# A change to a kernel

A Trainium2 kernel in raw Bass. Each change is traced through the code before it is run; then its result is given, and at the end why.

## The inputs

From the reference program:

~~~python
D_MODEL = 1024
BATCH = 1
SEQ = 256
DEPTH = 1
D_MIX = D_MODEL
ATTN_WIDTH = D_MIX // 2
N_DIFF_HEADS = 4
DIFF_HEAD_DIM = ATTN_WIDTH // (2 * N_DIFF_HEADS)
DIFF_V_DIM = 2 * DIFF_HEAD_DIM
ATTN_QK = N_DIFF_HEADS * 2 * DIFF_HEAD_DIM
POOL_WIDTH = D_MIX - ATTN_WIDTH
POOL_WINDOWS = (2, 4, 8, 16)
N_POOL_GROUPS = len(POOL_WINDOWS)
POOL_GROUP_DIM = POOL_WIDTH // N_POOL_GROUPS
D_IN_PROJ = 2 * ATTN_QK + ATTN_WIDTH + POOL_WIDTH
ROPE_THETA = 500000.0
ROPE_DIM = DIFF_HEAD_DIM // 4
Q_BLOCK = 128
N_EXPERTS = 32
TOP_K = 4
D_EXPERT = D_MODEL
SWIGLU_LIMIT = 7.0
SWIGLU_ALPHA = 1.702
MOE_BLOCK = 128
PLE_DIM = 256
EPS = 1e-6
N_Q_HEADS = 8
N_KV_HEADS = 2
GROUP = N_Q_HEADS // N_KV_HEADS
HEAD_DIM = 64
ROT_DIM = HEAD_DIM // 4
WINDOW = 128
ATTN_BLOCK = 128
ATTN_WIDTH_2 = N_Q_HEADS * HEAD_DIM
KV_WIDTH = N_KV_HEADS * HEAD_DIM
HGRN_HEADS = 4
HGRN_KEY_DIM = 128
HGRN_VAL_DIM = 128
HGRN_KEY_WIDTH = HGRN_HEADS * HGRN_KEY_DIM
HGRN_WIDTH = HGRN_HEADS * HGRN_VAL_DIM
def setup_inputs(seed=0):
    out = dict(first_inputs(seed))
    for name, value in second_inputs(seed + 1).items():
        if name != "x":
            out[name + "_2"] = value
    return out
def setup_inputs(seed=0):
    import zlib
    import numpy as np
    out = dict(_drawn_inputs(seed))
    spreads = {}
    factors = {'lam_k2': 5.372,
     'b_gate': 3.732,
     'b_up': 8.0,
     'b_down': 6.212,
     'ple_gate_norm': 6.747,
     'ple_post_norm': 5.24,
     'norm1_w_2': 4.134,
     'q_norm_w_2': 8.0,
     'k_norm_w_2': 7.299,
     'attn_sinks_2': 200.0,
     'hgrn_lower_bounds_2': 2.836,
     'hgrn_norm_w_2': 20.326,
     'b_router_group_2': 64.0,
     'b_router_expert_2': 64.0,
     'norm2_w_2': 8.0,
     'w_router_group_2': 3.638,
     'w_router_expert_2': 3.527,
     'w_gate_experts_2': 3.305,
     'w_up_experts_2': 3.115,
     'w_down_experts_2': 3.111}
    for name, (base, spread) in spreads.items():
        noise = np.random.default_rng([zlib.crc32(name.encode()), seed]).standard_normal(out[name].shape)
        drawn = base * np.exp(spread * noise) if base else spread * noise
        out[name] = __import__('jax').numpy.asarray(drawn.astype(out[name].dtype))
    for name, factor in factors.items():
        out[name] = (out[name] * factor).astype(out[name].dtype)
    return out
~~~

## The kernel

This version passes the check below. Parts that the changes do not touch are left out, as marked.

~~~python
import math
from contextlib import ExitStack
import numpy as np
import concourse.bass as bass
from concourse import mybir
# ... lines 6 to 11 stand in the diff
P = 128
T = 256
TT = T // P
D = 1024
DC = D // P
EPS = 1e-6
NEG = -1.0e30
E = 32
CAP, CAP2 = 64, 32
CAPS = (CAP, CAP2)
ROUNDS = (T // CAP, T // CAP2)
# ... lines 23 to 29 left out
A_NORM, F_NORM, G_NORM, N1_NORM, N2_NORM = range(5)
NORM_NTH = (1, 5, 6, 8, 11)
QK_NTH, SUB_NTH, EMB_NTH, QK2_NTH, HG_NTH = (2, 3), 4, 7, 9, 10
Q, K, U, V = range(4)
def two_blocks(nc, w, out):
    ctx = ExitStack()
    sems = {}
    def sem(name):
        if name not in sems:
            sems[name] = ctx.enter_context(nc.semaphore(name))
        return sems[name]
    def sb(name, shape, dt=F32):
        return ctx.enter_context(nc.sbuf_tensor(name, shape, dt))
    with ctx:
        ring = sb("ring", [P, SLOTS, SLOT])
        h = sb("h", [P, TT, D])
        xs = sb("xs", [P, TT, D])
        xT = sb("xT", [P, DC, T])
        Z = sb("Z", [P, TT, 4864])
        scr = sb("scr", [P, 9216])
        ps = ctx.enter_context(nc.psum_tensor("ps", [P, 8, 512], F32))
        ident = sb("ident", [P, P])
        zeros = sb("zeros", [P, P])
        ones = sb("ones", [P, P])
        mask_own = sb("mask_own", [P, 2 * P])
        mask_win = sb("mask_win", [P, 2 * P])
        tri = sb("tri", [P, P])
        pair = sb("pair", [P, LEVELS - 1, P // 2])
        iota = sb("iota", [P, CAP])
        sel = sb("sel", [P, E + 1])
# ... lines 60 to 65 stand in the diff
        ang = sb("ang", [P, 4, 8])
        red = sb("red", [P, 2, 4, 8])
        trig = sb("trig", [P, 2, 4, 8])
        qkw = sb("qkw", [P, 2, 64])
        qkw2 = sb("qkw2", [P, 2, 64])
        lams = sb("lams", [P, 4, 64])
        subln = sb("subln", [P, P])
        brt = sb("brt", [P, E])
        brt2 = sb("brt2", [P, 36])
# ... lines 75 to 80 left out
        def bank(k):
            return ps[:, k, :]
        ss, ms, rt, rstd = (st[:, 2 * k:2 * k + 2] for k in range(4))
# ... lines 84 to 95 left out
        post = Z[:, 1, 3840:4864]
        bias_gu = Z[:, 0, 0:512]
# ... lines 98 to 104 stand in the diff
        top = moe[:, 1128:1144].rearrange("p (a k) -> p a k", a=TT)
        few = moe[:, 1144:1256]
        one_hot = moe[:, 1256:1384].rearrange("p (a s) -> p a s", a=TT)
        gated = moe[:, 1384:1640].rearrange("p (a n) -> p a n", a=TT)
        back = moe[:, 1640:1896]
# ... lines 110 to 113 left out
        gates_T = moe[0:E, 3496:3496 + T]
        rows = (scr[:, 1024:1536], moe[:, 3432:3688])
        def cols(name, lo, n):
            src = w[name][0].rearrange("(p c) n -> p c n", p=P)
            return src[:, :, lo:lo + n], src.shape[1], n
        PARTS = (K, Q, U, V)
# ... lines 120 to 135 left out
        HC = (4, 2)
# ... lines 137 to 140 left out
        TOPK = (4, 2)
        NR = (32, 36)
        def expert_loads(k, e, s0):
            def src(name, text, **sizes):
# ... lines 145 to 215 left out
        def _(sp):
# ... lines 217 to 219 left out
            for s, (src, c, n) in enumerate(front):
                sp.dma_start(slot(s, c, n), src).then_inc(full[s], 16)
            n_late = [0]
            def late(dst, src):
                n_late[0] += 1
                sp.dma_start(dst, src, allow_slow_non_contiguous=src.shape[-1] * src.ap[-1][0] != src.shape[-1])\
# ... lines 226 to 231 stand in the diff
            late(brt2[:, 0:4], w["b_router_group_2"][0].partition_broadcast(P))
            late(brt2[:, 4:36], w["b_router_expert_2"][0].partition_broadcast(P))
            late(post, w["ple_post_norm"][0].partition_broadcast(P))
            late(sinks[:, :], w["attn_sinks_2"][0].partition_broadcast(P))
            late(lbc[:, :, :], w["hgrn_lower_bounds_2"].rearrange("l (h p) -> p l h", p=P))
            late(hnorm[:, :], w["hgrn_norm_w_2"][0].partition_broadcast(P))
            assert n_late[0] == N_LATE
            def experts(k, first):
                for u in range(PAIR[k]):
                    for s, dst, src in expert_loads(k, u, PER[k] * u):
                        first(s)
                        sp.dma_start(dst, src).then_inc(full[s], 16)
                with sp.Fori(1, E // PAIR[k]) as n:
                    for u in range(PAIR[k]):
                        for s, dst, src in expert_loads(k, n * PAIR[k] + u, PER[k] * u):
                            sp.wait_ge(free[s], n + FREE0[k][s])
                            sp.dma_start(dst, src).then_inc(full[s], 16)
                sp.wait_ge(sem("list"), k + 1)
                n = sp.value_load(lst[0:1, 0:1], min_val=0, max_val=NLIST)
                with sp.If(n > 0):
                    with sp.Fori(0, n) as i:
                        e = sp.value_load(lst[0:1, ds(i + 1, 1)], min_val=0, max_val=E - 1)
                        seen = [0] * SLOTS
                        for s, dst, src in expert_loads(k, e, 0):
# ... lines 256 to 259 left out
                            sp.dma_start(dst, src).then_inc(sem(f"over_full{k}_{s}"), 16)
# ... lines 261 to 268 left out
                    sp.wait_ge(sem("dense2"), middle[i - SLOTS][1])
                sp.dma_start(slot(s, c, n), src).then_inc(full[s], 16)
            last_use = [max(x[1] for x in middle[s::SLOTS]) for s in range(SLOTS)]
            experts(1, lambda s: sp.wait_ge(sem("dense2"), last_use[s]))
# ... lines 273 to 277 left out
        def _(pool):
            done = [0]
            def step(ins):
                ins.then_inc(sem("pool_chain"), 1)
                done[0] += 1
                pool.wait_ge(sem("pool_chain"), done[0])
# ... lines 284 to 288 left out
                               pattern=[[-1, P]], channel_multiplier=1).then_inc(sem("ident"), 1)
# ... lines 290 to 316 left out
            for s in range(2):
                v = poolM[:, s, :, s * P:(s + 1) * P]
                step(pool.tensor_tensor(v, v, ident[:, None, :].broadcast_to([P, 4, P]), ALU.subtract))
            pool.wait_ge(sem("ident"), 1)
            step(pool.tensor_tensor(sel[:, 0:E], ident[:, 0:E], ident[:, E:2 * E], ALU.add))
# ... lines 322 to 331 stand in the diff
                             (bias_gu[3 * E:4 * E, :], w["b_up"][0][:, 512:1024]),
                             (bias_dn, w["b_down"][0])):
                pool.dma_start(dst, src).then_inc(sem("router_loaded"), 16)
            pool.dma_start(p_tok, w["p"][0, 0].rearrange("(a p) n -> p a n", p=P)).then_inc(sem("p_loaded"), 16)
            step(pool.memset(pair[:, :, :], 1.0))
            for level in range(LEVELS - 1):
                n = 2 ** level
                v = pair[:, level, :].rearrange("p (b j) -> p b j", j=n)
                select(v, ALU.is_ge, 0.0, 0, [[-2 * n, P // 2 // n], [0, n]], 1)
# ... lines 341 to 348 stand in the diff
            def load(dst, src, name="small_loaded"):
                act.dma_start(dst, src, allow_slow_non_contiguous=src.shape[-1] * src.ap[-1][0] != src.shape[-1]).then_inc(sem(name), 16)
            def norm(k, ready):
                for a in range(TT):
                    ready(a)
                    act.activation(xs[:, a, :], h[:, a, :], ACT.Square,
                                   accum_out=ss[:, a:a + 1]).then_inc(sem("norm_sumsq"), 1)
                act.wait_ge(sem("mean_sq"), NORM_NTH[k])
                act.activation(rt, ms, ACT.Sqrt).then_inc(sem("root"), 1)
            norm(A_NORM, lambda a: act.wait_ge(sem(f"x_loaded{a}"), 16))
            for k, name in enumerate(("positions", "positions_2")):
# ... lines 360 to 372 left out
            def leave_z(j):
                part, a = PARTS[j // 2], j % 2
                act.wait_ge(sem("proj"), j + 1)
                act.wait_ge(sem("rstd"), 1)
# ... lines 377 to 380 left out
                act.activation(Z[:, a, lo:lo + 512], bank(j % 2), ACT.Identity, scale=rstd[:, a:a + 1]).then_inc(sem("z_copied"), 1)
            for j in range(2):
                leave_z(j)
            act.wait_ge(sem("mean_sq"), QK_NTH[0])
            act.activation(qrt[:, 16:32], qms[:, 16:32], ACT.Sqrt).then_inc(sem("root"), 1)
# ... lines 386 to 389 left out
            act.wait_ge(sem("mean_sq"), QK_NTH[1])
            act.activation(qrt[:, 0:16], qms[:, 0:16], ACT.Sqrt).then_inc(sem("root"), 1)
# ... lines 392 to 398 left out
            for g in range(2):
                act.copy(poolT[:, 2 * g:2 * g + 2, :], bank(2 + g).rearrange("p (g t) -> p g t", g=2)).then_inc(sem("pool_copied"), 1)
# ... lines 401 to 417 left out
            act.copy(wT[:, 4:8, :], bank(7).rearrange("p (g q) -> p g q", g=4)).then_inc(sem("w_copied_act"), 1)
            act.wait_ge(sem("mean_sq"), SUB_NTH)
            act.activation(qrt[:, 0:8], qms[:, 0:8], ACT.Sqrt).then_inc(sem("root"), 1)
            act.wait_ge(sem("mix_turned"), TT + 2)
# ... lines 422 to 427 stand in the diff
                        act.activation(few[:, 100 + 4 * a:104 + 4 * a], logit[:, a, 0:4], ACT.Exp, bias=few[:, 8 + a:9 + a],
                                       accum_out=few[:, 12 + a:13 + a]).then_inc(sem("group_exp"), 1)
                act.wait_ge(sem("top"), k + 1)
# ... lines 431 to 433 left out
                if k == 0:
                    act.wait_ge(sem("gates_turned"), 1)
                    act.copy(gates_T, bank(7)[0:E, 0:T]).then_inc(sem("gates_copied"), 1)
# ... lines 437 to 443 left out
                def leave_back(q, p):
                    after(act, k, q, "pe", "back", p)
                    act.copy(back, bank(7)[:, 0:T]).then_inc(done_by(q, "act", "back"), 1)
                def leave_hid(q, p):
                    after(act, k, q, "pe", "hid", p)
                    lo, n = ((T, T), (0, P))[k]
                    act.copy(hid[:, lo:lo + n], bank(7)[:, T:T + n]).then_inc(done_by(q, "act", "hid"), 1)
                def leave_y(q, p, n, s0):
                    stage(act, k, q, n, s0, "down")
                    act.copy(y[:, 0:(512, 256)[k]], bank((7, 5)[k])[:, 0:(512, 256)[k]]).then_inc(done_by(q, "act", "y"), 1)
                def leave_rows(q, p):
                    after(act, k, q, "pe", "gathered", p)
                    act.copy(rows[k], bank(6)[:, 0:(512, 256)[k]]).then_inc(done_by(q, "act", "rows"), 1)
# ... lines 457 to 489 left out
            experts(0, lambda a: act.wait_ge(sem("residual"), 3 + a))
# ... lines 491 to 494 left out
                act.wait_ge(sem("dense2"), 2 + 2 * a)
                act.activation(junk2[:, a, :], ps[:, 2 * a:2 * a + 2, :].rearrange("p b n -> p (b n)"), ACT.Square,
                               accum_out=ss[:, a:a + 1]).then_inc(sem("emb_sumsq"), 1)
            act.wait_ge(sem("mean_sq"), EMB_NTH)
            act.activation(rt, ms, ACT.Sqrt).then_inc(sem("root"), 1)
            for b in range(4):
                n, a = b // 2, b % 2
                act.wait_ge(sem("dense2"), 5 + b)
                act.activation(xs[:, a, 512 * n:512 * (n + 1)], bank(4 + b), ACT.Sigmoid).then_inc(sem("ple_gate"), 1)
            norm(N1_NORM, lambda a: act.wait_ge(sem("embedded"), a + 1))
            def leave(i):
                act.wait_ge(sem("dense2"), 9 + i)
                b, a = bank(i % 2), i % 2
                if i < 2:
                    ins = act.copy(Z[:, a, 0:512].rearrange("p (i j d) -> p j i d", i=4, j=2),
                                   b.rearrange("p (j i d) -> p j i d", j=2, i=4))
                elif i < 4:
                    ins = act.copy(Z[:, a, 512:768], b[:, 0:256])
                elif i < 6:
                    ins = act.copy(hq[:, 512 * a:512 * (a + 1)], b)
                elif i < 8:
                    ins = act.activation(fg[:, 512 * a:512 * (a + 1)], b, ACT.Sigmoid)
                elif i < 12:
                    lo = 768 + 512 * ((i - 8) // 2)
                    ins = act.copy(Z[:, a, lo:lo + 512], b)
                else:
                    lo = 1792 + 512 * ((i - 12) // 2)
                    ins = act.activation(Z[:, a, lo:lo + 512], b, ACT.Sigmoid)
# ... lines 523 to 525 left out
            act.wait_ge(sem("mean_sq"), QK2_NTH)
            act.activation(qrt[:, 0:20], qms[:, 0:20], ACT.Sqrt).then_inc(sem("root"), 1)
# ... lines 528 to 552 left out
            act.wait_ge(sem("mean_sq"), HG_NTH)
            act.activation(qrt[:, 0:8], qms[:, 0:8], ACT.Sqrt).then_inc(sem("root"), 1)
# ... lines 555 to 558 left out
            experts(1, lambda a: act.wait_ge(sem("residual"), 7 + a))
        @block.vector
        def _(dve):
            done = [0]
            def step(ins):
                ins.then_inc(sem("dve_chain"), 1)
                done[0] += 1
                dve.wait_ge(sem("dve_chain"), done[0])
            tt, ts, stt = dve.tensor_tensor, dve.tensor_scalar, dve.scalar_tensor_tensor
            def norm(k):
                dve.wait_ge(sem("norm_sumsq"), 2 * (k + 1))
                ts(ms, ss, 1.0 / D, EPS, ALU.mult, ALU.add).then_inc(sem("mean_sq"), 1)
                dve.wait_ge(sem("root"), NORM_NTH[k])
                step(dve.reciprocal(rstd, rt))
                for a in range(TT):
                    ts(xs[:, a, :], h[:, a, :], rstd[:, a:a + 1], None, ALU.mult).then_inc(sem("norm_xs"), 1)
                for b in range(4):
                    a, half = b // 2, b % 2
                    dve.wait_ge(sem("norm_turned"), 4 * k + b + 1)
                    tt(xT[:, 4 * half:4 * half + 4, a * P:(a + 1) * P], bank(b).rearrange("p (c t) -> p c t", c=4),
                       gcol[:, k, 4 * half:4 * half + 4, None].broadcast_to([P, 4, P]), ALU.mult)\
                        .then_inc(sem("norm_xT"), 1)
# ... lines 581 to 583 left out
                ts(qms[:, 0:ngroup], qss[:, 0:ngroup], 1.0 / width, EPS, ALU.mult, ALU.add).then_inc(sem("mean_sq"), 1)
                dve.wait_ge(sem("root"), nth)
# ... lines 586 to 600 left out
                dve.wait_ge(sem("norm_turned"), b + 1)
                tt(xT[:, 4 * half:4 * half + 4, a * P:(a + 1) * P], bank(4 + b).rearrange("p (c t) -> p c t", c=4),
                   gcol[:, A_NORM, 4 * half:4 * half + 4, None].broadcast_to([P, 4, P]), ALU.mult)\
                    .then_inc(sem("norm_xT"), 1)
            dve.wait_ge(sem("norm_sumsq"), 2)
            ts(ms, ss, 1.0 / D, EPS, ALU.mult, ALU.add).then_inc(sem("mean_sq"), 1)
            dve.wait_ge(sem("root"), NORM_NTH[A_NORM])
            dve.reciprocal(rstd, rt).then_inc(sem("rstd"), 1)
# ... lines 609 to 635 left out
                ts(means_qk[:, part], sums_qk[:, part], 1.0 / 64, EPS, ALU.mult, ALU.add).then_inc(sem("mean_sq"), 1)
                dve.wait_ge(sem("root"), nth)
# ... lines 638 to 672 left out
            for a in range(TT):
                dve.wait_ge(sem("pool_y"), a + 1)
                tt(xs[:, a, 512:1024], bank(4 + a), pscale, ALU.mult).then_inc(sem("mix_ready"), 1)
# ... lines 676 to 689 left out
            step(tt(o, o, qrs[:, 0:8, None].broadcast_to([P, 8, P]), ALU.mult))
            for a in range(TT):
                tt(xs[:, a, 0:512].rearrange("p (g d) -> p g d", d=P), o[:, 4 * a:4 * a + 4, :],
                   subln[:, None, :].broadcast_to([P, 4, P]), ALU.mult).then_inc(sem("mix_ready"), 1)
# ... lines 694 to 739 stand in the diff
                    dve.wait_ge(sem("group_exp"), TT)
                    step(tt(few[:, 2:4], few[:, 2:4], few[:, 12:14], ALU.mult))
                step(dve.reciprocal(few[:, 6:8], few[:, 2:4]))
                tt(gat[:, :, :], gat[:, :, :], few[:, 6:8, None].broadcast_to([P, TT, E]), ALU.mult)\
                    .then_inc(sem("gates"), 1)
                dve.wait_ge(sem("ranks"), k + 1)
# ... lines 746 to 756 stand in the diff
                        dve.tensor_copy(pick_bias, sel[:, ds(e, 1)].broadcast_to([P, CAP])).then_inc(done_by(q, "dve", "bias"), 1)
                def gather(q, p):
                    after(dve, k, q, "pe", "turned", p)
                    c = (4, 2)[k]
                    by_chunk = dict(c=c, j=DC // c)
                    tt(picked[:, 0:DC * CAPS[k]].rearrange("p (c j s) -> p c j s", **by_chunk),
                       bank(6)[:, 0:DC * CAPS[k]].rearrange("p (c j s) -> p c j s", **by_chunk),
                       gcol[:, (F_NORM, N2_NORM)[k], :].rearrange("p (j c) -> p c j", **by_chunk)[:, :, :, None]
                       .broadcast_to([P, c, DC // c, CAPS[k]]), ALU.mult).then_inc(done_by(q, "dve", "picked"), 1)
                def gate(q, p, e, r):
                    for a in range(TT):
                        ts(gated[:, a].rearrange("p (j s) -> p j s", s=CAPS[k]),
                           iota[:, None, 0:CAPS[k]].broadcast_to([P, P // CAPS[k], CAPS[k]]), rank[:, a, ds(r, 1)],
                           gat[:, a, ds(e, 1)], ALU.is_equal, ALU.mult).then_inc(done_by(q, "dve", "gated"), 1)
# ... lines 771 to 789 left out
                def leave(q, p):
                    if k == 0:
                        after(dve, k, q, "pe", "hid", p)
                        dve.tensor_copy(hid[:, 0:T], bank(5)[:, 0:T]).then_inc(done_by(q, "dve", "hid"), 1)
# ... lines 794 to 796 left out
                cnt, extra, start = few[0:E, 16:17], few[0:E, 17:18], few[0:E, 18:19]
                step(dve.tensor_copy(cnt, bank(5)[0:E, 64:65]))
# ... lines 799 to 823 stand in the diff
                        choose(q, p + 1)
                        activate(q, p, p, 0)
# ... lines 826 to 847 left out
                with dve.If(n > 0):
                    with dve.Fori(0, n) as p:
# ... lines 850 to 853 left out
                        gather(q, p)
                        gate(q, p, e, r)
# ... lines 856 to 863 stand in the diff
                    else:
                        row = h[:, a, :].rearrange("p (t n) -> p t n", t=4)
                        ins = tt(row, ps[:, 0:4, 256 * a:256 * (a + 1)], row, ALU.add)
                    ins.then_inc(sem("moe_out"), 1)
# ... lines 868 to 870 left out
            ts(ms, ss, 1.0 / D, EPS, ALU.mult, ALU.add).then_inc(sem("mean_sq"), 1)
            dve.wait_ge(sem("root"), EMB_NTH)
# ... lines 873 to 876 left out
            for b in range(4):
# ... lines 878 to 881 left out
                ins = tt(h[:, a, r], h[:, a, r], emb[:, a, r], ALU.add)
                if n == 0:
                    step(ins)
                else:
                    ins.then_inc(sem("embedded"), 1)
            tt(lb[:, 2, :], lbc[:, 0, :], lbc[:, 1, :], ALU.subtract).then_inc(sem("lb_diff"), 1)
# ... lines 888 to 893 left out
            ts(qms[:, 0:20], qss[:, 0:20], 1.0 / 64, EPS, ALU.mult, ALU.add).then_inc(sem("mean_sq"), 1)
            dve.wait_ge(sem("root"), QK2_NTH)
# ... lines 896 to 901 left out
            for k in range(3):
                dve.wait_ge(sem("qk_turned"), 4 + k + 1)
                if k < 2:
                    ins = dve.tensor_copy(qT2[:, :, k * P:(k + 1) * P], bank(4 + k).rearrange("p (i t) -> p i t", i=4))
                else:
                    ins = dve.tensor_copy(kT2, bank(6)[:, 0:T])
# ... lines 908 to 1002 left out
            ts(qms[:, 0:8], qss[:, 0:8], 1.0 / P, EPS, ALU.mult, ALU.add).then_inc(sem("mean_sq"), 1)
            dve.wait_ge(sem("root"), HG_NTH)
# ... lines 1005 to 1009 left out
            for b in range(4):
                a, n = b // 2, b % 2
                dve.wait_ge(sem("dense2"), 29 + b)
                r = slice(512 * n, 512 * (n + 1))
                tt(xs[:, a, r], bank(b), Z[:, a, 1792 + 512 * n:2304 + 512 * n], ALU.mult).then_inc(sem("branch_a"), 1)
# ... lines 1015 to 1018 left out
            for b in range(4):
                a, n = b // 2, b % 2
                dve.wait_ge(sem("dense2"), 33 + b)
                r = slice(512 * n, 512 * (n + 1))
                t = scr[:, 2048 + 512 * b:2560 + 512 * b]
                step(tt(t, bank((6, 7, 4, 5)[b]), Z[:, a, 2816 + 512 * n:3328 + 512 * n], ALU.mult))
                tt(xs[:, a, r], xs[:, a, r], t, ALU.add).then_inc(sem("mixed"), 1)
            for b in (0, 2):
# ... lines 1027 to 1037 stand in the diff
            def turn(dst, src, c, stride, n, who):
                for i in range(n):
                    last = pe.transpose(dst[:, i * P:(i + 1) * P], src[:, c + i:c + i + stride * (P - 1) + 1:stride], ident[:, :])
                last.then_inc(sem(who), 1)
# ... lines 1042 to 1048 stand in the diff
                pe.wait_ge(sem(f"x_loaded{b // 2}"), 16)
                turn(bank(4 + b), h[:, b // 2, :], 4 * (b % 2), DC, 4, "norm_turned")
            def project_in(j):
                u, a = j // 2, j % 2
                pe.wait_ge(sem("norm_xT"), 2 * a + 2)
# ... lines 1054 to 1104 left out
            def turn_w(k, a, kt, b):
                pe.wait_ge(sem("w_ready"), a + 1)
                for i in range(4):
                    src = (sc0, sc1)[a][:, i, kt * P:(kt + 1) * P]
# ... lines 1109 to 1139 left out
            for b in range(1, 4):
                out_half(b, 1)
# ... lines 1142 to 1166 stand in the diff
                pe.matmul(rk[:, E:2 * E], tri[:, :], msk[:, 1], start=False, stop=True)
                for a in range(TT):
                    last = pe.matmul(bank(5)[0:E, 64:65], msk[:, a], ones[:, 0:1], start=a == 0, stop=a == TT - 1)
                last.then_inc(sem("ranks"), 1)
                if k == 0:
                    pe.wait_ge(sem("gates"), 1)
# ... lines 1173 to 1175 left out
                def gather_rows(q, p):
                    after(pe, k, q, "dve", "one_hot", p)
                    n, c = CAPS[k], (4, 2)[k]
# ... lines 1179 to 1185 stand in the diff
                    after(pe, k, q, "act", "rows", p)
                    n = (4, 2)[k]
                    for c in range(n):
                        last = pe.transpose(bank(6)[:, c * P:(c + 1) * P], rows[k][:, c:n * P:n], ident[:, :])
                    last.then_inc(done_by(q, "pe", "turned"), 1)
                def halves(dst, lhsT, rhs, start):
                    for j in range(2):
                        last = pe.matmul(dst[CAP * j:CAP * (j + 1)], lhsT, rhs(j), start=start, stop=True,
                                         skip_group_check=True)
# ... lines 1195 to 1227 left out
                def hid_turn(q, p):
                    after(pe, k, q, "dve", "hidden", p)
                    for c in range(HC[0] if k == 0 else 0):
                        dst = bank(5)[:, c * P:(c + 1) * P] if c < HC[k] - 2 else bank(7)[:, T + c % 2 * P:T + (c % 2 + 1) * P]
# ... lines 1232 to 1274 left out
                def main(n, s0):
                    def filled(s):
                        pe.wait_ge(full[s0 + s], 16 * LOADS[k][s] * (n + 1) + 16 * FULL0[k][s0 + s])
# ... lines 1278 to 1299 stand in the diff
                        hid_turn(q, p)
                        turn_rows(q, p + 1)
# ... lines 1302 to 1306 left out
                else:
# ... lines 1308 to 1322 left out
                        overlapped(2 * n + 1, n, 3, (2 * n, n, 0))
                        overlapped(2 * n + 2, n + 1, 0, (2 * n + 1, n, 3))
# ... lines 1325 to 1336 stand in the diff
                with pe.If(n > 0):
                    with pe.Fori(0, n) as p:
# ... lines 1339 to 1355 left out
            pe.wait_ge(sem("norm_xT"), 4 * G_NORM + 4)
# ... lines 1357 to 1367 left out
                          lambda c: v_p[:, c, 512 * n:512 * (n + 1)], 2).then_inc(sem("dense2"), 1)
# ... lines 1369 to 1372 left out
                dense(bank(4 + b), tile(a), lambda c: v[:, c, :], DC).then_inc(sem("dense2"), 1)
            norm(N1_NORM)
            pe.wait_ge(sem("norm_xT"), 4 * N1_NORM + 4)
# ... lines 1376 to 1390 left out
                last.then_inc(sem("dense2"), 1)
# ... lines 1392 to 1447 left out
            def turn_p(ks):
                for k in ks:
# ... lines 1450 to 1456 left out
                    for i in range(4):
                        src = sA0[:, g0 + i, :] if k < 2 else sA1[:, g0 + i, (k // 2 - 1) * P:(k // 2) * P]
# ... lines 1459 to 1505 left out
            for b in range(4):
                a, n = b // 2, b % 2
                dense(bank(b), lambda c: Z[:, a, c * P:(c + 1) * P], lambda c: v_a[:, c, 512 * n:512 * (n + 1)], 4)\
                    .then_inc(sem("dense2"), 1)
# ... lines 1510 to 1516 left out
            for b in range(4):
                a, n = b // 2, b % 2
                dense(bank((6, 7, 4, 5)[b]), lambda c: Z[:, a, 768 + c * P:768 + (c + 1) * P],
                      lambda c: v_h[:, c, 512 * n:512 * (n + 1)], 4).then_inc(sem("dense2"), 1)
# ... lines 1521 to 1525 left out
            for b in range(4):
                n, a = b // 2, b % 2
# ... lines 1528 to 1536 stand in the diff
         "norm1_w_2", "w_in_2", "q_norm_w_2", "k_norm_w_2", "attn_sinks_2", "hgrn_lower_bounds_2", "hgrn_norm_w_2",
         "w_branch_attn_2", "w_branch_hgrn_2", "w_out_2", "norm2_w_2", "w_router_group_2", "b_router_group_2",
         "w_router_expert_2", "b_router_expert_2", "w_gate_experts_2", "w_up_experts_2", "w_down_experts_2"]
# ... lines 1540 to 1552 left out
~~~

## The check

Each version is built for the chip and then run in the instruction-level simulator with its race detector on. The run must end, and the outputs must be finite and agree with the reference within bounds. A version can fail by a data race, a semaphore race, a deadlock, NaN or inf, wrong values, a read of memory that it has not written, or a refusal by the build. The simulator fills memory that was never written with NaN and refuses most reads of bytes that still belong to an earlier tile.

## Change 1, to the kernel above

~~~diff
--- before.py
+++ after.py
@@ -6,6 +6,7 @@
 from concourse.bass import ds
 F32 = mybir.dt.float32
 I32 = mybir.dt.int32
+BF16 = mybir.dt.bfloat16
 ALU = mybir.AluOpType
 ACT = mybir.ActivationFunctionType
 X = mybir.AxisListType.X
@@ -60,6 +61,8 @@
         pcol = sb("pcol", [P, 1])
         thr = sb("thr", [P, sum(ROUNDS) - 2])
         gcol = sb("gcol", [P, 5, DC])
+        gchunk = sb("gchunk", [P, 2, DC])
+        sel2 = sb("sel2", [P, 36])
         freq = sb("freq", [P, ROT // 2])
         posi = sb("posi", [P, 2 * TT], I32)
         posf = sb("posf", [P, 2 * TT])
@@ -98,7 +101,11 @@
         bias_dn = Z[0:E, 0, 2048:3072]
         act_g, act_t, act_h = (Z[:, 0, 3072 + 512 * k:3584 + 512 * k] for k in range(3))
         moe = Z[:, 1, :]
-        wrt = moe[:, 0:288].rearrange("p (c e) -> p c e", c=DC)
+        wrt = moe[:, 0:256].rearrange("p (c e) -> p c e", c=DC)
+        wrt2 = scr[:, 5120:5632].rearrange("p (c e) -> p c e", c=DC)
+        part = scr[:, 2048:2304]
+        STRIPS = (4, 2)
+        TURN_BANKS = ((2, 3, 6, 7), (0, 1, 2, 3))
         logit = moe[:, 288:360].rearrange("p (a e) -> p a e", a=TT)
         msk, gat, eqs, pre = (moe[:, 360 + 64 * k:424 + 64 * k].rearrange("p (a e) -> p a e", a=TT) for k in range(4))
         rank = moe[:, 616:1128].rearrange("p (a r) -> p a r", a=TT)
@@ -226,6 +233,8 @@
                     .then_inc(sem("late_loaded"), 16)
             for k, name in enumerate(("ffn_norm", "ple_gate_norm", "norm1_w_2", "norm2_w_2")):
                 late(gcol[:, k + 1, :], w[name][0].rearrange("(p c) -> p c", p=P))
+            for k, name in enumerate(("ffn_norm", "norm2_w_2")):
+                late(gchunk[:, k, :], w[name][0].rearrange("(c p) -> p c", p=P))
             for k, name in enumerate(("q_norm_w_2", "k_norm_w_2")):
                 late(qkw2[:, k, :], w[name][0].partition_broadcast(P))
             late(brt[:, :], w["b_router"][0].partition_broadcast(P))
@@ -322,10 +331,11 @@
             for r in (2, 3):
                 step(pool.tensor_tensor(sel[:, 0:E], sel[:, 0:E], ident[:, r * E:(r + 1) * E], ALU.add))
             step(pool.memset(sel[:, E:E + 1], 0.0))
+            step(pool.tensor_tensor(sel2[:, :], ident[:, 0:36], ident[:, 64:100], ALU.add))
             step(pool.memset(st[:, 150:152], 0.0))
             pool.memset(st[:, 152:153], 0.0).then_inc(sem("consts"), 1)
             pool.wait_ge(sem("mix_ready"), 4)
-            for dst, src in ((wrt[:, :, 0:E], w["w_router"][0].rearrange("(p c) e -> p c e", p=P)),
+            for dst, src in ((wrt, w["w_router"][0].rearrange("(c p) e -> p c e", p=P)),
                              (bias_gu[0:E, :], w["b_gate"][0][:, 0:512]),
                              (bias_gu[E:2 * E, :], w["b_gate"][0][:, 512:1024]),
                              (bias_gu[2 * E:3 * E, :], w["b_up"][0][:, 0:512]),
@@ -341,8 +351,9 @@
                 select(v, ALU.is_ge, 0.0, n - 1, [[2 * n, P // 2 // n], [0, n]], -1)
             pool.memset(st[:, 153:154], 0.0).then_inc(sem("pairs"), 1)
             pool.wait_ge(sem("mixed"), 4)
-            for dst, src in ((wrt[:, :, 0:4], w["w_router_group_2"][0].rearrange("(p c) e -> p c e", p=P)),
-                             (wrt[:, :, 4:36], w["w_router_expert_2"][0].rearrange("(p c) e -> p c e", p=P))):
+            step(pool.memset(wrt2, 0.0))
+            for dst, src in ((wrt2[:, :, 0:4], w["w_router_group_2"][0].rearrange("(c p) e -> p c e", p=P)),
+                             (wrt2[:, :, 4:36], w["w_router_expert_2"][0].rearrange("(c p) e -> p c e", p=P))):
                 pool.dma_start(dst, src).then_inc(sem("router_loaded"), 16)
         @block.scalar
         def _(act):
@@ -422,6 +433,8 @@
             act.copy(xT[:, 0:4, P:2 * P], bank(7).rearrange("p (g t) -> p g t", g=4)).then_inc(sem("mix_copied_act"), 1)
             def experts(k, ready):
                 norm((F_NORM, N2_NORM)[k], ready)
+                act.wait_ge(sem("partial"), k + 1)
+                act.copy(part, bank(4)[:, 0:T]).then_inc(sem("partial_copied"), 1)
                 if k == 1:
                     act.wait_ge(sem("group_max"), 1)
                     for a in range(TT):
@@ -694,46 +707,69 @@
             dve.wait_ge(sem("mix_turned"), TT + 1)
             dve.tensor_copy(xT[:, 0:4, 0:P], bank(6).rearrange("p (g t) -> p g t", g=4)).then_inc(sem("mix_copied_dve"), 1)
             dve.wait_ge(sem("late_loaded"), 16 * N_LATE)
-            for b in range(4):
+            def residual(k, b):
                 n, a = b // 2, b % 2
-                dve.wait_ge(sem("out1"), b + 1)
+                if k == 0:
+                    dve.wait_ge(sem("out1"), b + 1)
+                else:
+                    dve.wait_ge(sem("dense2"), 37 + b)
                 v = h[:, a, 512 * n:512 * n + 512]
-                tt(v, bank((4, 5, 0, 1)[b]), v, ALU.add).then_inc(sem("residual"), 1)
+                tt(v, bank(((4, 5, 0, 1), (4, 5, 6, 7))[k][b]), v, ALU.add).then_inc(sem("residual"), 1)
+            def leave_turned(k, b):
+                n, a = b // 2, b % 2
+                dve.wait_ge(sem("norm_turned"), 4 * (F_NORM, N2_NORM)[k] + b + 1)
+                tt(xT[:, 4 * n:4 * n + 4, a * P:(a + 1) * P], bank(TURN_BANKS[k][b]).rearrange("p (c t) -> p c t", c=4),
+                   gchunk[:, k, 4 * n:4 * n + 4, None].broadcast_to([P, 4, P]), ALU.mult).then_inc(sem("norm_xT"), 1)
             def experts(k):
-                norm((F_NORM, N2_NORM)[k])
                 off = NR[k] - E
+                residual(k, 0)
+                residual(k, 1)
+                leave_turned(k, 0)
+                residual(k, 2)
+                leave_turned(k, 1)
+                residual(k, 3)
+                leave_turned(k, 2)
+                leave_turned(k, 3)
+                dve.wait_ge(sem("norm_sumsq"), 2 * ((F_NORM, N2_NORM)[k] + 1))
+                ts(ms, ss, 1.0 / D, EPS, ALU.mult, ALU.add).then_inc(sem("mean_sq"), 1)
+                dve.wait_ge(sem("root"), NORM_NTH[(F_NORM, N2_NORM)[k]])
+                step(dve.reciprocal(rstd, rt))
                 dve.wait_ge(sem("logits"), k + 1)
                 dve.wait_ge(sem("router_loaded"), 16 * (6, 8)[k])
-                step(tt(logit[:, :, 0:NR[k]], bank(4)[:, 0:TT * NR[k]].rearrange("p (a e) -> p a e", a=TT),
-                        (brt, brt2)[k][:, None, 0:NR[k]].broadcast_to([P, TT, NR[k]]), ALU.add))
+                for a in range(TT):
+                    ins = stt(out=logit[:, a, 0:NR[k]], in0=bank(6)[:, NR[k] * a:NR[k] * (a + 1)], scalar=rstd[:, a:a + 1],
+                              in1=(brt, brt2)[k][:, 0:NR[k]], op0=ALU.mult, op1=ALU.add)
+                step(ins)
                 lg = logit[:, :, off:off + E]
                 if k == 1:
+                    grp = logit[:, :, 0:4]
+                    step(dve.tensor_reduce(few[:, 4:6], grp, X, ALU.max))
+                    ts(few[:, 8:10], few[:, 4:6], -1.0, None, ALU.mult).then_inc(sem("group_max"), 1)
+                    step(tt(eqs[:, :, 0:4], grp, few[:, 4:6, None].broadcast_to([P, TT, 4]), ALU.is_equal))
                     for a in range(TT):
-                        grp = logit[:, a, 0:4]
-                        step(dve.tensor_reduce(few[:, 4 + a:5 + a], grp, X, ALU.max))
-                        step(ts(eqs[:, a, 0:4], grp, few[:, 4 + a:5 + a], None, ALU.is_equal))
-                        step(dve.tensor_tensor_scan(pre[:, a, 0:4], ones[:, 0:4], eqs[:, a, 0:4], 0.0, ALU.mult, ALU.add))
-                        step(ts(pre[:, a, 0:4], pre[:, a, 0:4], 1.0, None, ALU.is_le))
-                        step(tt(msk[:, a, 0:4], pre[:, a, 0:4], eqs[:, a, 0:4], ALU.mult))
-                        le = lg[:, a].rearrange("p (g e) -> p g e", g=4)
-                        gm = msk[:, a, 0:4, None].broadcast_to([P, 4, 8])
-                        step(tt(le, le, gm, ALU.mult))
-                        step(ts(msk[:, a, 0:4], msk[:, a, 0:4], 1.0, -NEG, ALU.subtract, ALU.mult))
-                        step(tt(le, le, gm, ALU.add))
-                    ts(few[:, 8:10], few[:, 4:6], -1.0, None, ALU.mult).then_inc(sem("group_max"), 1)
+                        ins = dve.tensor_tensor_scan(pre[:, a, 0:4], ones[:, 0:4], eqs[:, a, 0:4], 0.0, ALU.mult, ALU.add)
+                    step(ins)
+                    step(stt(out=msk[:, :, 0:4], in0=pre[:, :, 0:4], scalar=1.0, in1=eqs[:, :, 0:4], op0=ALU.is_le, op1=ALU.mult))
+                    le = lg.rearrange("p a (g e) -> p a g e", g=4)
+                    gm = msk[:, :, 0:4, None].broadcast_to([P, TT, 4, 8])
+                    step(tt(le, le, gm, ALU.mult))
+                    step(ts(msk[:, :, 0:4], msk[:, :, 0:4], 1.0, -NEG, ALU.subtract, ALU.mult))
+                    step(tt(le, le, gm, ALU.add))
                 for a in range(TT):
-                    step(dve.max(top[:, a], lg[:, a]))
-                    last = top[:, a, TOPK[k] - 1:TOPK[k]]
-                    step(ts(msk[:, a], lg[:, a], last, None, ALU.is_gt))
-                    step(ts(eqs[:, a], lg[:, a], last, None, ALU.is_equal))
-                    step(dve.tensor_reduce(few[:, 2 + a:3 + a], msk[:, a], X, ALU.add))
-                    step(dve.tensor_tensor_scan(pre[:, a], ones[:, 0:E], eqs[:, a], few[:, 2 + a:3 + a], ALU.mult, ALU.add))
-                    step(ts(pre[:, a], pre[:, a], float(TOPK[k]), None, ALU.is_le))
-                    step(tt(eqs[:, a], eqs[:, a], pre[:, a], ALU.mult))
-                    tt(msk[:, a], msk[:, a], eqs[:, a], ALU.add).then_inc(sem("chosen"), 1)
+                    ins = dve.max(top[:, a], lg[:, a])
+                step(ins)
                 ts(few[:, 0:TT], top[:, :, 0], -1.0, None, ALU.mult).then_inc(sem("top"), 1)
+                last = top[:, :, TOPK[k] - 1:TOPK[k]].broadcast_to([P, TT, E])
+                tt(eqs[:, :, :], lg, last, ALU.is_equal)
+                step(tt(msk[:, :, :], lg, last, ALU.is_gt))
+                step(dve.tensor_reduce(few[:, 2:4], msk[:, :, :], X, ALU.add))
+                for a in range(TT):
+                    ins = dve.tensor_tensor_scan(pre[:, a], ones[:, 0:E], eqs[:, a], few[:, 2 + a:3 + a], ALU.mult, ALU.add)
+                step(ins)
+                step(stt(out=eqs[:, :, :], in0=pre[:, :, :], scalar=float(TOPK[k]), in1=eqs[:, :, :], op0=ALU.is_le, op1=ALU.mult))
+                tt(msk[:, :, :], msk[:, :, :], eqs[:, :, :], ALU.add).then_inc(sem("chosen"), 1)
                 dve.wait_ge(sem("gate_exp"), 2 * k + TT)
-                dve.wait_ge(sem("chosen"), 2 * k + TT)
+                dve.wait_ge(sem("chosen"), k + 1)
                 step(tt(gat[:, :, :], gat[:, :, :], msk[:, :, :], ALU.mult))
                 step(dve.tensor_reduce(few[:, 2:4], gat[:, :, :], X, ALU.add))
                 if k == 1:
@@ -746,11 +782,13 @@
                 base = pre
                 rk = bank(5)[:, 0:TT * E].rearrange("p (a e) -> p a e", a=TT)
                 step(stt(out=base, in0=rk, scalar=1.0, in1=msk[:, :, :], op0=ALU.add, op1=ALU.mult))
-                for r in range(ROUNDS[k]):
-                    step(ts(rank[:, :, E * r:E * (r + 1)], base, -1.0 - CAPS[k] * r, None, ALU.add))
+                def ranks_in(r):
+                    return ts(rank[:, :, E * r:E * (r + 1)], base, -1.0 - CAPS[k] * r, None, ALU.add)
+                step(ranks_in(0))
                 def choose(q, r):
                     for a in range(TT):
-                        ts(one_hot[:, a, 0:CAPS[k]], iota[:, 0:CAPS[k]], rank[:, a, ds(r, 1)], None, ALU.is_equal)\
+                        ts(one_hot[:, a, 0:CAPS[k]], iota[:, 0:CAPS[k]], rank[:, a, ds(r, 1)], rstd[:, a:a + 1],
+                           ALU.is_equal, ALU.mult)\
                             .then_inc(done_by(q, "dve", "one_hot"), 1)
                 def choose_bias(q, e):
                     if k == 0:
@@ -799,25 +837,28 @@
                 over = few[0:E, 20:19 + ROUNDS[k]]
                 step(ts(over, thr[0:E, 0:ROUNDS[0] - 1] if k == 0 else thr[0:E, ROUNDS[0] - 1:], cnt, None, ALU.is_lt))
                 dve.tensor_reduce(extra, over, X, ALU.add).then_inc(sem("extra"), 1)
+                for r in range(1, ROUNDS[k]):
+                    ins = ranks_in(r)
+                step(ins)
                 dve.wait_ge(sem("starts"), k + 1)
-                step(dve.tensor_copy(start, bank(5)[0:E, 72:73]))
+                step(dve.tensor_copy(start, bank(7)[0:E, 400:401]))
                 dve.wait_ge(sem("extra"), k + 1)
                 step(tt(few[0:E, 19:20], start, extra, ALU.add))
                 within = few[0:E, 32:48]
                 step(ts(few[0:E, 48:64], iota[0:E, 0:NLIST], few[0:E, 19:20], None, ALU.is_lt))
                 step(ts(within, iota[0:E, 0:NLIST], start, None, ALU.is_ge))
                 tt(within, within, few[0:E, 48:64], ALU.mult).then_inc(sem("within"), 1)
+                dve.wait_ge(sem("gates"), k + 1)
+                gather(q, 0)
                 dve.wait_ge(sem("rows"), k + 1)
                 row = few[0:1, 64:112]
-                step(dve.tensor_copy(row[:, 0:33], bank(5)[0:1, 96:129]))
+                step(dve.tensor_copy(row[:, 0:33], bank(7)[0:1, 410:443]))
                 r1 = row[:, 17:33]
                 step(tt(r1, iota[0:1, 0:NLIST], r1, ALU.subtract))
                 step(ts(r1, r1, 1.0, float(E), ALU.add, ALU.mult))
                 step(tt(r1, r1, row[:, 1:17], ALU.add))
                 step(ts(r1, r1, float(ROUNDS[k] * E - 1), None, ALU.min))
                 dve.tensor_copy(lst[0:1, 0:33], row[:, 0:33]).then_inc(sem("list"), 1)
-                dve.wait_ge(sem("gates"), k + 1)
-                gather(q, 0)
                 if k == 0:
                     with dve.Fori(0, E) as p:
                         gate(q, p, p, p)
@@ -856,8 +897,6 @@
                         activate(q, p, p, 0)
                         leave(q, p)
                         after(dve, k, q, "pe", "scattered", p)
-                if k == 0:
-                    dve.wait_ge(sem("down_bias"), 1)
                 for a in range(TT):
                     if k == 0:
                         ins = tt(h[:, a, :], ps[:, 2 * a:2 * a + 2, :].rearrange("p b n -> p (b n)"), h[:, a, :], ALU.add)
@@ -1027,11 +1066,6 @@
                 dve.wait_ge(sem("mix_turned"), 4 + b + 1)
                 dve.tensor_copy(xT[:, 0:4, (b // 2) * P:(b // 2 + 1) * P],
                                 bank(b).rearrange("p (g t) -> p g t", g=4)).then_inc(sem("mix_copied_dve"), 1)
-            for b in range(4):
-                n, a = b // 2, b % 2
-                dve.wait_ge(sem("dense2"), 37 + b)
-                v = h[:, a, 512 * n:512 * n + 512]
-                tt(v, bank(4 + b), v, ALU.add).then_inc(sem("residual"), 1)
             experts(1)
         @block.tensor
         def _(pe):
@@ -1042,7 +1076,7 @@
             def norm(k):
                 for b in range(4):
                     if b % 2 == 0:
-                        pe.wait_ge(sem("norm_xs"), 2 * (k - 1) + b // 2 + 1)
+                        pe.wait_ge(sem("norm_xs"), 2 * (k - 2) + b // 2 + 1)
                     turn(bank(b), xs[:, b // 2, :], 4 * (b % 2), DC, 4, "norm_turned")
             pe.wait_ge(sem("ident"), 1)
             for b in range(4):
@@ -1142,25 +1176,42 @@
             pe.wait_ge(sem("mix_ready"), 2 * TT)
             for a in range(TT):
                 turn_chunks(bank(6 + a), xs[:, a, 0:512])
+            def turn_h(k, b):
+                n, a = b // 2, b % 2
+                pe.wait_ge(sem("residual"), 4 * k + b + 1)
+                for i in range(4):
+                    last = pe.transpose(bank(TURN_BANKS[k][b])[:, i * P:(i + 1) * P], h[:, a, 512 * n + i * P:512 * n + (i + 1) * P], ident[:, :])
+                last.then_inc(sem("norm_turned"), 1)
             for b in range(4):
                 if b == 0:
                     pe.wait_ge(sem("mix_copied_dve"), 1)
                 elif b == 1:
                     pe.wait_ge(sem("mix_copied_act"), 3)
                 out_half(b, 0).then_inc(sem("out1"), 1)
+                if b >= 1:
+                    turn_h(0, b - 1)
             def experts(k):
-                norm((F_NORM, N2_NORM)[k])
-                pe.wait_ge(sem("norm_xT"), 4 * (F_NORM, N2_NORM)[k] + 4)
+                turn_h(k, 3)
                 pe.wait_ge(sem("router_loaded"), 16 * (6, 8)[k])
+                wr, width = (wrt, wrt2)[k], P // STRIPS[k]
+                for n in range(2):
+                    pe.wait_ge(sem("norm_xT"), 4 * (F_NORM, N2_NORM)[k] + 2 * n + 2)
+                    for c in range(4 * n, 4 * n + 4):
+                        s = c % STRIPS[k]
+                        last = pe.matmul(bank(4)[width * s:width * (s + 1), 0:T], wr[:, c, :], xT[:, c, :],
+                                         start=c < STRIPS[k], stop=c >= DC - STRIPS[k], skip_group_check=True)
+                last.then_inc(sem("partial"), 1)
+                pe.wait_ge(sem("partial_copied"), k + 1)
                 for a in range(TT):
-                    for c in range(DC):
-                        last = pe.matmul(bank(4)[:, NR[k] * a:NR[k] * (a + 1)], xT[:, c, a * P:(a + 1) * P],
-                                         wrt[:, c, 0:NR[k]], start=c == 0, stop=c == DC - 1)
+                    last = pe.matmul(bank(6)[:, NR[k] * a:NR[k] * (a + 1)], part[:, a * P:(a + 1) * P],
+                                     (sel[:, 0:E], sel2[:, :])[k], start=True, stop=True)
                 last.then_inc(sem("logits"), 1)
-                pe.wait_ge(sem("norm_xT"), 4 * (F_NORM, N2_NORM)[k] + 4)
-                for b in range(2 * TT):
-                    pe.matmul(bank(b), zeros[:, :], h[:, 0, 0:512], start=True, stop=True)
-                pe.wait_ge(sem("chosen"), 2 * k + TT)
+                if k == 1:
+                    nothing = zeros[:, :].bitcast(BF16)
+                    for b in range(4):
+                        for a in range(TT):
+                            pe.matmul(bank(b)[:, a * T:(a + 1) * T], nothing[:, 0:P], nothing, start=True, stop=True)
+                pe.wait_ge(sem("chosen"), k + 1)
                 rk = bank(5)[:, 0:64]
                 pe.matmul(rk[:, 0:E], tri[:, :], msk[:, 0], start=True, stop=True)
                 pe.matmul(rk[:, E:2 * E], ones[:, :], msk[:, 0], start=True, stop=False)
@@ -1179,7 +1230,7 @@
                     for a in range(TT):
                         for j in range(DC // c):
                             last = pe.matmul(bank(6)[n * j:n * (j + 1), 0:P * c].rearrange("p (q c) -> p q c", c=c), one_hot[:, a, 0:n],
-                                             xs[:, a, :].rearrange("p (q c) -> p q c", c=DC)[:, :, c * j:c * (j + 1)],
+                                             h[:, a, :].rearrange("p (q c) -> p q c", c=DC)[:, :, c * j:c * (j + 1)],
                                              start=a == 0, stop=a == TT - 1, skip_group_check=True)
                     last.then_inc(done_by(q, "pe", "gathered"), 1)
                 def turn_rows(q, p):
@@ -1278,22 +1329,28 @@
                     return s0, filled, lambda s: free[s0 + s]
                 q = f"m{k}_"
                 gather_rows(q, 0)
+                pe.wait_ge(sem("extra"), k + 1)
+                if k == 0:
+                    pe.wait_ge(sem("gates_copied"), 1)
+                pe.matmul(bank(7)[0:E, 400:401], tri[0:E, 0:E], few[0:E, 17:18], start=True, stop=True)\
+                    .then_inc(sem("starts"), 1)
                 turn_rows(q, 0)
-                pe.wait_ge(sem("extra"), k + 1)
-                pe.matmul(bank(5)[0:E, 72:73], tri[0:E, 0:E], few[0:E, 17:18], start=True, stop=True)\
-                    .then_inc(sem("starts"), 1)
                 pe.wait_ge(sem("within"), k + 1)
-                row = bank(5)[0:1, 96:129]
+                row = bank(7)[0:1, 410:443]
                 pe.matmul(row[:, 0:1], ones[0:E, 0:1], few[0:E, 17:18], start=True, stop=True)
                 pe.matmul(row[:, 1:17], pcol[0:E, :], few[0:E, 32:48], start=True, stop=True)
                 pe.matmul(row[:, 17:33], few[0:E, 18:19], few[0:E, 32:48], start=True, stop=True)\
                     .then_inc(sem("rows"), 1)
                 if k == 0:
-                    pe.wait_ge(sem("gates_copied"), 1)
                     def chained(p, prev):
                         gate_up(q, p, *main(p, 0))
                         if prev is not None:
                             scatter(q, prev)
+                        else:
+                            for a in range(TT):
+                                for j in range(2):
+                                    pe.matmul(bank(2 * a + j), gates_T[:, a * P:(a + 1) * P], bias_dn[:, 512 * j:512 * (j + 1)],
+                                              start=True, stop=True, skip_group_check=True)
                         back_turn(q, p)
                         gather_rows(q, p + 1)
                         after(pe, k, q, "act", "back", p)
@@ -1325,12 +1382,6 @@
                     overlapped(E - 1, E // 2 - 1, 3, (E - 2, E // 2 - 1, 0))
                     down(q, E - 1, *main(E // 2 - 1, 3))
                     scatter(q, E - 1)
-                if k == 0:
-                    for a in range(TT):
-                        for j in range(2):
-                            last = pe.matmul(bank(2 * a + j), gates_T[:, a * P:(a + 1) * P], bias_dn[:, 512 * j:512 * (j + 1)],
-                                             start=False, stop=True, skip_group_check=True)
-                    last.then_inc(sem("down_bias"), 1)
                 pe.wait_ge(sem("list"), k + 1)
                 n = pe.value_load(lst[0:1, 0:1], min_val=0, max_val=NLIST)
                 q = f"o{k}_"
@@ -1528,9 +1579,11 @@
                 pe.wait_ge(*middle_full(15 + n))
                 v = slot(3 + n, DC, 512)
                 dense(bank(4 + b), tile(a), lambda c: v[:, c, :], DC).then_inc(sem("dense2"), 1)
+                if b >= 1:
+                    turn_h(1, b - 1)
             experts(1)
 N_SMALL = 2 + 4 + 3
-N_LATE = 4 + 2 + 7
+N_LATE = 4 + 2 + 2 + 7
 NAMES = ["x", "p", "positions", "attn_norm", "w_in", "q_norm", "k_norm", "lam_q1", "lam_k1", "lam_q2", "lam_k2",
          "subln", "w_pool", "pool_scale", "w_out", "ffn_norm", "w_router", "b_router", "w_gate", "b_gate", "w_up",
          "b_up", "w_down", "b_down", "ple_gate_norm", "w_ple_gate", "w_ple_proj", "ple_post_norm", "positions_2",
~~~

### Trace

1. The hunks in order.
- BF16 is added, as are gchunk [P,2,8] and sel2 [P,36].
- wrt shrinks to 256 columns. wrt2 is scr 5120:5632 and part is scr 2048:2304. STRIPS and TURN_BANKS are new.
- SP adds two gchunk loads, and N_LATE goes from 13 to 15.
- Pool builds sel2, loads the routers in (c p) order and zeroes wrt2.
- ACT copies bank 4 to part (partial, partial_copied).
- DVE: residual and leave_turned are interleaved inside experts. Logits are scaled by rstd from bank 6, top-k is batched, one_hot is scaled by rstd, ranks are split, starts and rows move to bank 7, gather(0) moves earlier, and the down_bias wait goes. The residual loop before experts(1) goes.
- PE: the norm_xs base becomes k-2. turn_h is interleaved with the output projections. Strip matmuls go to bank 4, the zeroing becomes BF16 for k=1 only, gather reads h, and the bias matmuls move into the first chained call.

2. Counts. The late calls are 4+2+2+2 (gcol, gchunk, qkw2, brt and brt2's first) plus brt2's second, post, sinks, lbc and hnorm, which is 15 = N_LATE. norm_xs: A_NORM and the two expert norms no longer raise it, so G_NORM starts at 2*(2-2)=0 and N1_NORM at 2. The base k-2 agrees. norm_turned keeps four per norm: turn_h(0,0..3) gives 5..8, and leave_turned(0,b) waits for 4*1+b+1, which is 5..8. Both counts close.

3. Layout of the new router. turn_h transposes h[:, a, 512n+128i ...], so chunk c=4n+i holds feature 128c+p. gchunk and wrt use "(c p)", which agrees. For k=0 the strips are 32 wide at partitions 0, 32, 64 and 96, and sel sums four of them. For k=1 they are 64 wide and sel2 = ident[:,0:36]+ident[:,64:100]. `start=c < STRIPS[k]` gives each strip one start, and the PSUM page of the Trainium skill limits that clear to the quadrants written, so strips in bank 4 do not clear one another. The arithmetic holds.

4. PSUM banks of the interleave for k=0. Outputs go to banks 4, 5, 0, 1 and turns to 2, 3, 6, 7. Bank 6 was read by the DVE copy (mix_copied_dve 1, waited at b=0) and bank 7 by ACT (mix_copied_act 3, waited at b=1). turn_h(0,2) into bank 6 comes after both waits. For k=1, outputs use 4..7 and turns 0..3. The bank choice holds for these accesses; earlier users of banks 2 and 3 are in lines left out.

5. Is xT free when leave_turned writes it? The mix stage fills it: `dve.tensor_copy(xT[:, 0:4, 0:P], bank(6)...)` and `act.copy(xT[:, 0:4, P:2 * P], bank(7)...)`. These are the attention chunks that out_half(b, 0) needs: b=0 waits for mix_copied_dve and b=1 for mix_copied_act. The body of out_half is left out, but its outputs are fixed by residual: `n, a = b // 2, b % 2`, so bank b holds tokens of tile a=b%2 and columns of half n.
Output partitions are tokens, so out_half(0,0) and out_half(2,0) both take xT tile 0, while b=1 and b=3 take tile 1.

6. First trips on PE, by hand: out_half(0,0) with out1=1; out_half(1,0) with out1=2; turn_h(0,0), which waits residual>=1 and raises norm_turned to 5; out_half(2,0) with out1=3; turn_h(0,1) raising norm_turned to 6; out_half(3,0) with out1=4; turn_h(0,2).
On DVE: residual(0,0) waits out1>=1; residual(0,1) waits out1>=2; leave_turned(0,0) waits norm_turned>=5 and writes xT[:, 0:4, 0:P].

7. Does anything hold leave_turned(0,0) until out_half(2,0) has read xT[:, 0:4, 0:P]? Its two conditions are out1>=2 and norm_turned>=5, both raised by PE instructions issued before out_half(2,0). The first DVE wait on out1>=3 is in residual(0,2), which follows leave_turned(0,0). No PE wait between turn_h(0,0) and out_half(2,0) names norm_xT either. So the DVE write of turned chunks and the PE read of mix chunks share bytes with nothing ordering them.
The next pair repeats it: leave_turned(0,1) writes xT[:, 0:4, P:2P] after out1>=3 and norm_turned>=6, while out_half(3,0) still has to read tile 1. leave_turned(0,2) follows residual(0,3), hence out1>=4, and is ordered.

8. The removed order. Before, experts(0) began on DVE after all four residuals, so out1>=4 preceded every xT write. On PE, norm(F_NORM) was called after the loop. Both protections went with the interleave.

9. The k=1 side. `dense(bank(4 + b), tile(a), ..., DC)` is followed by turn_h(1, b-1) for b>=1, and the mix was copied to xT just before by `dve.tensor_copy(xT[:, 0:4, ...])`. tile's definition is left out. If it is the xT tile, dense b=2 meets leave_turned(1,0) in the same way.

10. Remaining places. The BF16 zero matmuls write 256-column halves. The second start clears the bits of the first half, but a later start=False then overwrites zero data, with the same sum. They follow norm_xT 4*N2+4, so banks 0..3 are drained. The k=0 bias matmuls start banks 0..3 after gates_copied, before the first scatter.
The dropped down_bias wait leaves the final k=0 read of banks 0..3 resting on a scattered wait in left-out lines, which cannot be settled here. Other users of scr 2048:2304 and 5120:5632 are also partly unseen.

11. Weighing. The overlap in step 7 exists on every schedule, because no semaphore joins the two accesses, and it comes before the router, expert and bias changes have any effect. If the write lands early the values are wrong too, but the race detector should report the unordered pair first. The forecast is a data race on xT between leave_turned(0,0) and out_half(2,0).

Verdict before the run: it fails with a data race (chance of passing: 5 in 100).

### Result

The version failed with a data race.

~~~text
RaceCondition: Single-core race (core 0)
WRITE(xT) without proper synchronization with prior op READ(xT) which is PE instruction #197, but this WRITE is only synchronized with PE instructions through #196.
Prior Instruction I-2206 :  PE Matmult wait:S[slot_full5]>=16 out=[dt.float32@ps_set:[[4096, 128], [1, 512]]] in=[dt.float32@ring_set+20480:[[24576, 128], [1, 512]], dt.float32@xT_set:[[2048, 128], [1, 128]]] start_tensor_calc=False stop_tensor_calc=False tile_size=(128, 128) tile_position=(0, 0) 
Current Instruction I-1059 : DVE TensorTensor wait:S[norm_turned]>=5 out=[dt.float32@xT_set:[[2048, 128], [256, 4], [1, 128]]] in=[dt.float32@ps_set+1024:[[4096, 128], [1, 512]], dt.float32@gchunk_set:[[16, 128], [1, 4], [0, 128]]] op=AluOpType.mult  update:S[norm_xT]++1
~~~

## Trying a fix

Step 7 found it: DVE I-1059 is `leave_turned(k, 0)` at norm_turned>=5, and PE #197, I-2206, is the unread matmul of `out_half(2, 0)`, one past #196. Each turned write must follow the residual two places later, for k=1 as well; reordering DVE supplies that.

~~~diff
--- before.py
+++ after.py
@@ -725,8 +725,8 @@
                 residual(k, 0)
                 residual(k, 1)
+                residual(k, 2)
                 leave_turned(k, 0)
-                residual(k, 2)
+                residual(k, 3)
                 leave_turned(k, 1)
-                residual(k, 3)
                 leave_turned(k, 2)
                 leave_turned(k, 3)
~~~

`residual(k, 2)` now waits for out1>=3 or dense2>=39 before tile 0 is overwritten, and `residual(k, 3)` covers tile 1. No count changes, and PE needs only earlier residuals to reach those outputs, so no cycle arises. The remaining risk is a hidden fault: reuse of scr by `part` and `wrt2`, bank 7, or the dropped down_bias wait, which rest partly on left-out lines. A pass is more likely than not. Chance of passing: 75 in 100.

The patched version passed the check.

The pass confirms that the new order lets every wait complete and leaves nothing the check reports; the patched version was not run on a chip. It cures the fault: both early writes now follow the last projection reads of their tiles. It gives up their overlap with those reads. "Each turned write must follow the residual two places later" fits only b=0 and b=1; no such residual exists for b=2 and b=3. The k=1 half rests on the left-out `tile` and was not tested alone.

## Why change 1 failed

The overview of the Trainium skill gives the rule: engines are independent, and unsynchronised access to the same memory is a real hazard. An engine's count does not cover what it issues after the increment. Before the change, DVE ran all four residuals, the last behind `out1 >= 4`, before the norm wrote xT. A chip could mix new chunks into the projection (not run).

The trace in hindsight. The forecast was right, by the right cause: steps 5 to 7 decided it.

Step 2 is false where it says "A_NORM and the two expert norms no longer raise it": the old base `2 * (k - 1)` gives 0 for F_NORM, so A_NORM did not raise norm_xs before either. The new base still agrees.

The result settles step 5's inference about `out_half`: the matmul into bank 0 reads tile 0. The second pair of step 7, `leave_turned(0, 1)` against `out_half(3, 0)`, and step 9's conditional case were not reported; in the patched version `residual(k, 3)` and `residual(k, 2)` stand before those writes. Step 9 rested on the left-out `tile`. Step 10's scatter and scr points also rest on left-out lines; the passing run reported no fault there.

To carry over. When a norm's transposes are interleaved with a projection that still reads the buffer the norm will fill, check that some wait the writing engine has passed by then, the write's own or an earlier one, orders each early write after the last projection matmul reading those bytes. In the patched version the write's own `norm_turned` wait still does not; the wait in the residual before it does. Coverage of an earlier read is not enough, since a semaphore raised between two PE reads orders nothing for the later one.
